# A change to a kernel

A Trainium2 kernel in Tile. Each change is traced through the code before it is run; then its result is given, and at the end why.

## The inputs

From the reference program:

~~~python
D_MODEL = 4096
BATCH = 1
SEQ = 256
DEPTH = 1
MEM_LEN = 256
SWA_HEADS = 16
SWA_KV_HEADS = 4
SWA_HEAD_DIM = 128
WINDOW = 128
BLOCK = 128
M_HEADS = 4
M_QK_DIM = 128
M_V_DIM = 256
M_CHUNK = 128
CONV_WIDTH = 4
X_HEADS = 4
X_HEAD_DIM = 256
NUM_BUCKETS = 32
MAX_DISTANCE = 128
SWA_W = SWA_HEADS * SWA_HEAD_DIM
SWA_KV_W = SWA_KV_HEADS * SWA_HEAD_DIM
M_QK_W = M_HEADS * M_QK_DIM
M_V_W = M_HEADS * M_V_DIM
X_W = X_HEADS * X_HEAD_DIM
MIX_W = SWA_W + M_V_W + X_W
IN_SPLITS = (
    SWA_W, SWA_KV_W, SWA_KV_W, SWA_W,
    M_QK_W, M_QK_W, M_V_W, M_HEADS, M_HEADS, M_V_W, M_V_W,
    X_W, X_W,
)
IN_W = sum(IN_SPLITS)
DEEPNORM_ALPHA = (2.0 * DEPTH) ** 0.25
DEEPNORM_BETA = (8.0 * DEPTH) ** -0.25
LN_EPS = 1e-5
HEAD_NORM_EPS = 1e-6
kernel_name = "hymba_swa_mlstm_memxattn_deepnorm"
_first_inputs = setup_inputs
_narrow_inputs = setup_inputs
~~~

The reference program's inputs, by name, type and shape:

~~~text
x: float32 [1, 256, 4096]
mem: float32 [1, 256, 4096]
w_in: float32 [4096, 11272]
conv_w: float32 [4, 1024]
conv_b: float32 [1024]
b_i: float32 [4]
b_f: float32 [4]
m_norm_g: float32 [1024]
rel_bias: float32 [32, 16]
sinks: float32 [16]
w_mem_kv: float32 [4096, 2048]
w_out: float32 [4096, 4096]
ln_g: float32 [4096]
ln_b: float32 [4096]
~~~

## The kernel

This version passes the check below.

~~~python
import math
from collections import deque
from contextlib import ExitStack
from functools import partial
import concourse.bass as bass
import concourse.tile as tile
from concourse import mybir
from concourse._compat import with_exitstack
F32 = mybir.dt.float32
F32R = mybir.dt.float32r
AF = mybir.ActivationFunctionType
ALU = mybir.AluOpType
AX = mybir.AxisListType
P = 128
D = 4096
T = 256
KT = D // P
NEG = -1.0e30
ALPHA = 2.0 ** 0.25
LN_EPS = 1e-5
HEAD_NORM_EPS = 1e-6
LOOK = 2
HELD = 8
WARM = 2
QS = 128 ** -0.5
XS = 256 ** -0.5
A_Q, A_K, A_V, A_Z = 0, 2048, 2560, 3072
M_Q, M_K, M_V, M_I, M_F, M_O, M_Z = 5120, 5632, 6144, 7168, 7172, 7176, 8200
C_Q, C_Z = 9224, 10248
K_ORDER = list(range(16, 24)) + list(range(24, 32)) + list(range(0, 16))
@with_exitstack
def hybrid_layer(ctx, tc, t, out):
    nc = tc.nc
    PSUM = bass.MemoryType.PSUM
    const = ctx.enter_context(tc.tile_pool(name="const", bufs=1))
    unit = ctx.enter_context(tc.tile_pool(name="unit", bufs=34))
    raws = ctx.enter_context(tc.tile_pool(name="raws", bufs=4))
    his = ctx.enter_context(tc.tile_pool(name="his", bufs=3))
    los = ctx.enter_context(tc.tile_pool(name="los", bufs=3))
    half = ctx.enter_context(tc.tile_pool(name="half", bufs=6))
    quarter = ctx.enter_context(tc.tile_pool(name="quarter", bufs=6))
    small = ctx.enter_context(tc.tile_pool(name="small", bufs=2))
    dram = ctx.enter_context(tc.tile_pool(name="dram", bufs=1, space=bass.MemoryType.DRAM))
    acc = ctx.enter_context(tc.tile_pool(name="acc", bufs=4, space=PSUM))
    att = ctx.enter_context(tc.tile_pool(name="att", bufs=4, space=PSUM))
    def U(name, shape=(P, 4, 256), dt=F32):
        return unit.tile(list(shape), dt, name=name, tag="u")
    def H(name, shape=(P, 2, 256), dt=F32):
        return half.tile(list(shape), dt, name=name, tag="h")
    def Q(name, shape=(P, T), dt=F32):
        return quarter.tile(list(shape), dt, name=name, tag="q")
    def psum(name, shape):
        tl = att.tile([P, 512], F32, name=name, tag="att")
        n = 1
        for s in shape[1:]:
            n *= s
        v = tl[: shape[0], :n]
        if len(shape) == 3:
            v = v.rearrange("p (a b) -> p a b", a=shape[1])
        elif len(shape) == 4:
            v = v.rearrange("p (a b c) -> p a b c", a=shape[1], b=shape[2])
        return v
    wr, wc, wv = t["w_rows"], t["w_cols"], t["w_mv"]
    stream, ready, stages = deque(), deque(), deque()
    clock = [0, 0]
    behind = [None]
    def split(hi, lo, raw):
        nc.scalar.copy(hi, raw)
        nc.vector.tensor_tensor(lo, raw, hi.bitcast(F32), op=ALU.subtract)
    def raw_tile():
        return raws.tile([P, 1024], F32, name="raw", tag="raw")
    def act_tile(c):
        return U(f"act{c}", (P, 2, 2, 256), F32R)
    def load_act(src, dst, c):
        raw = raw_tile()
        nc.sync.dma_start(raw, src[:, c * 1024:(c + 1) * 1024])
        for u in range(2):
            a = act_tile(u)
            split(a[:, :, 0], a[:, :, 1],
                  raw[:, u * 512:(u + 1) * 512].rearrange("p (a b) -> p a b", a=2))
            dst.append(a)
    def w_tiles(pool):
        if pool == "unit":
            return [U(nm, (P, 1024), F32R) for nm in ("hiu", "lou")]
        return [his.tile([P, 1024], F32R, name="hi", tag="hi"),
                los.tile([P, 1024], F32R, name="lo", tag="lo")]
    def load_w(src, shape, pool=""):
        n = shape[0] * shape[1]
        hi, lo = w_tiles(pool)
        raw = raw_tile()
        nc.sync.dma_start(raw[:, :n], src)
        split(hi[:, :n], lo[:, :n], raw[:, :n])
        return [v[:, :n].rearrange("p (a b) -> p a b", a=shape[0]) for v in (hi, lo)]
    def load_first(act, dst, w):
        ra, rw = raw_tile(), raw_tile()
        hi, lo = w_tiles("")
        a = [act_tile(0), act_tile(1)]
        for k in range(4):
            r = ra[:, k * 256:(k + 1) * 256]
            nc.sync.dma_start(r, act[:, k * 256:(k + 1) * 256])
            split(a[k // 2][:, k % 2, 0], a[k // 2][:, k % 2, 1], r)
            if k < 2:
                s = slice(k * 512, (k + 1) * 512)
                nc.sync.dma_start(rw[:, s], w[:, s])
                split(hi[:, s], lo[:, s], rw[:, s])
        dst.extend(a)
        ready.append([v.rearrange("p (a b) -> p a b", a=2) for v in (hi, lo)])
    def fetch(look=LOOK):
        while stream and len(ready) <= look:
            item = stream.popleft()
            if item[0] == "act":
                load_act(*item[1:])
            elif item[0] == "first":
                load_first(*item[1:])
            else:
                ready.append(load_w(*item[1:]))
        return ready.popleft()
    def later(fn, gap=2):
        stages.append((fn, gap, clock[0]))
    def pump():
        clock[0] += 1
        while stages and clock[0] >= stages[0][1] + max(stages[0][2], clock[1]):
            clock[1] = clock[0]
            with tc.issue_after(behind[0].ins):
                stages.popleft()[0]()
    def flush():
        while stages:
            stages.popleft()[0]()
    def act_of(act, k):
        a = act[k // 2]
        return a[:, k % 2, 0], a[:, k % 2, 1]
    def mm3(o, xhl, w, kk, tok, cols, first, last):
        xh, xl = xhl
        wh, wl = w[0][:, kk, cols], w[1][:, kk, cols]
        nc.tensor.matmul(o, xh[:, tok], wh, start=first, stop=False)
        nc.tensor.matmul(o, xh[:, tok], wl, start=False, stop=False)
        behind[0] = nc.tensor.matmul(o, xl[:, tok], wh, start=False, stop=last)
    tiles = [slice(0, P), slice(P, T)]
    def rows_tiles():
        return [acc.tile([P, 512], F32, name=f"rows{i}", tag="acc") for i in range(2)]
    def rows_block(get, ncol):
        ps = rows_tiles()
        for g in range(16):
            w = fetch()
            for kk in range(2):
                n = 2 * g + kk
                for i in range(2):
                    mm3(ps[i][:, :ncol], get(n), w, kk, tiles[i], slice(0, ncol), n == 0, n == KT - 1)
            pump()
        return ps
    def cols_block(act, out):
        ps = acc.tile([P, 2, T], F32, name="cols", tag="acc")
        for g in range(4):
            wh, wl = fetch()
            for kk in range(8):
                k = 8 * g + kk
                a = act[k // 2][:, k % 2]
                nc.tensor.matmul(ps, wh[:, kk], a, start=(k == 0), stop=False)
                behind[0] = nc.tensor.matmul(ps[:, 0], wl[:, kk], a[:, 0], start=False, stop=(k == KT - 1))
            pump()
        low = Q("low")
        nc.scalar.copy(low, ps[:, 1])
        nc.vector.tensor_tensor(out, ps[:, 0], low, op=ALU.add)
        return out
    mem, x = [], []
    mem_k, x_k = partial(act_of, mem), partial(act_of, x)
    def plan_rows(b, n=1):
        stream.extend(("w", wr[bb, g], (2, 512)) for bb in range(b, b + n) for g in range(16))
    def plan_cols(b, n):
        stream.extend(("w", wc[bb, g], (8, P)) for bb in range(b, b + n) for g in range(4))
    stream.append(("first", t["memT"], mem, wr[0, 0]))
    for g in range(1, 16):
        if g % 2 == 0:
            stream.append(("act", t["memT"], mem, g // 2))
        stream.append(("w", wr[0, g], (2, 512)))
    plan_rows(1)
    for j in range(8):
        for g in range(4):
            stream.append(("w", wc[j, g], (8, P)))
            if g == (1 if j == 7 else 0):
                stream.append(("act", t["xT"], x, j))
    plan_cols(8, 8)
    stream.extend(("w", wv[b, g], (2, 344)) for b in range(3) for g in range(16))
    plan_cols(16, 8)
    plan_rows(2, 4)
    plan_cols(24, 4)
    plan_rows(6)
    plan_cols(28, 40)
    plan_rows(7, 7)
    stream.extend(("w", wr[14, g], (2, 512), "unit" if g >= 11 else "") for g in range(16))
    idle = H("idle", (P, 512))
    nc.vector.memset(idle, 0.0)
    ips = psum("idle_ps", (P, 512))
    for _ in range(WARM):
        nc.tensor.matmul(ips, idle[:, :P], idle, start=True, stop=True)
    memv = [[U(f"memv{i}{v}", (P, 1024), F32R) for v in "hl"] for i in range(2)]
    for b in range(2):
        ps = rows_block(mem_k, 512)
        for i in range(2):
            split(*[v[:, b * 512:(b + 1) * 512] for v in memv[i]], ps[i])
    def cload(name, shape, src):
        c = const.tile(list(shape), F32, name=name)
        nc.gpsimd.dma_start(c, src)
        return c
    ident = cload("ident", (P, P), t["ident"])
    causal = cload("causal", (P, P), t["causal"])
    sel = cload("sel", (4, 4, P), t["sel"])
    sink = cload("sink", (P, 16), t["sinks"].partition_broadcast(P))
    convw = cload("convw", (P, 8, 4), t["conv_w"])
    convb = cload("convb", (P, 8), t["conv_b"])
    bi, bf = cload("bi", (4, 1), t["b_i"]), cload("bf", (4, 1), t["b_f"])
    buck = cload("buck", (33, 384), t["buckets"])
    rb = const.tile([33, 16], F32, name="rb")
    nc.gpsimd.dma_start(rb[:32], t["rel_bias"])
    nc.gpsimd.dma_start(rb[32:33], t["neg"])
    ones4 = const.tile([4, P], F32, name="ones4")
    nc.vector.memset(ones4, 1.0)
    bias_d = const.tile([16, 384], F32, name="bias_d")
    bias_dram = [dram.tile([4, P, 384], F32, name=f"bias_dram{g}") for g in range(4)]
    def bias_stage():
        ps = psum("bias_ps", (16, 384))
        nc.tensor.matmul(ps, rb, buck, start=True, stop=True)
        nc.scalar.copy(bias_d, ps)
    def bias_spread(g):
        nc.gpsimd.dma_start(bias_dram[g], bias_d[4 * g:4 * g + 4].unsqueeze(1).to_broadcast([4, P, 384]))
    later(bias_stage)
    for g in range(4):
        later(partial(bias_spread, g), 8)
    def load_bias(g):
        b = U(f"bias{g}")
        src = bass.AP(bias_dram[g].tensor, bias_dram[g].offset + 127,
                      [[383, P], [P * 384, 4], [1, 256]])
        nc.gpsimd.dma_start(b, src)
        return b
    def pair(name, n=4, w=T):
        return [U(f"{name}{v}", (P, n, w), F32R) for v in "hl"]
    def product3(o, lhs, rhs, first=True, last=True):
        nc.tensor.matmul(o, lhs[0], rhs[0], start=first, stop=False)
        nc.tensor.matmul(o, lhs[0], rhs[1], start=False, stop=False)
        nc.tensor.matmul(o, lhs[1], rhs[0], start=False, stop=last)
    memk = [pair(f"memk{i}") for i in range(2)]
    def cols_split(act, dst, j):
        z = cols_block(act, Q("z"))
        split(dst[0][:, j], dst[1][:, j], z)
    for j in range(8):
        cols_split(mem, memk[j // 4], j % 4)
    cq = [pair(f"cq{i}") for i in range(2)]
    co = [U(f"co{i}") for i in range(2)]
    def cross_head(h):
        p, pT = H("c_p"), [H(f"c_pT{v}", dt=F32R) for v in "hl"]
        def scores():
            sc = psum("c_sc", (P, 2, 256))
            for i in range(2):
                for d in range(2):
                    j = 2 * h + d
                    product3(sc[:, i], [v[:, j % 4, i * P:(i + 1) * P] for v in cq[j // 4]],
                             [v[:, j % 4] for v in memk[j // 4]], d == 0, d == 1)
            nm = small.tile([P, 2], F32, name="c_nm")
            nc.vector.tensor_reduce(nm, sc, axis=AX.X, op=ALU.max, negate=True)
            nc.vector.tensor_scalar_mul(nm, nm, XS)
            ssum = small.tile([P, 2], F32, name="c_sum")
            for i in range(2):
                nc.scalar.activation(p[:, i], sc[:, i], AF.Exp, bias=nm[:, i:i + 1], scale=XS,
                                     accum_out=ssum[:, i:i + 1])
            rs = small.tile([P, 2], F32, name="c_rs")
            nc.vector.reciprocal(rs, ssum)
            for i in range(2):
                nc.vector.tensor_scalar_mul(p[:, i], p[:, i], rs[:, i:i + 1])
        def turn():
            tp = psum("c_tp", (P, 2, 2, P))
            for m in range(2):
                for i in range(2):
                    nc.tensor.transpose(tp[:, m, i], p[:, i, m * P:(m + 1) * P], ident)
            split(*[v.rearrange("p a b -> p (a b)") for v in pT], tp.rearrange("p a b c -> p (a b c)"))
        def values():
            o = psum("c_o", (P, 2, 256))
            for d in range(2):
                s = slice(h * 256 + d * P, h * 256 + (d + 1) * P)
                for m in range(2):
                    product3(o[:, d], [v[:, s] for v in memv[m]], [v[:, m] for v in pT], m == 0, m == 1)
            nc.vector.tensor_copy(co[h // 2][:, (h % 2) * 2:(h % 2) * 2 + 2], o)
        later(scores)
        later(turn)
        later(values)
    for j in range(8):
        cols_split(x, cq[j // 4], j % 4)
        if j % 2:
            cross_head(j // 2)
    vext = [U(f"vext{i}", (P, 4, 257)) for i in range(2)]
    gate = [small.tile([P, 8], F32, name=f"gate{i}", bufs=1) for i in range(2)]
    for i in range(2):
        nc.gpsimd.memset(vext[i][:, :, 256:257], 1.0)
    for b in range(3):
        ps = rows_block(x_k, 344)
        lo, hi = b * 344, (b + 1) * 344
        for i in range(2):
            for h in range(4):
                s, e = max(lo, h * 256), min(hi, (h + 1) * 256)
                if s < e:
                    nc.scalar.copy(vext[i][:, h, s - h * 256:e - h * 256], ps[i][:, s - lo:e - lo])
            if b == 2:
                nc.vector.tensor_copy(gate[i], ps[i][:, 336:344])
    g4_units = []
    def g4(name, n=T):
        if n == 1:
            return small.tile([4, 1], F32, name=name, bufs=1)
        k = len(g4_units)
        g4_units.append(U(f"g4_{k // 4}", (4, 4, T)) if k % 4 == 0 else g4_units[k - k % 4])
        return g4_units[k][:, k % 4, :n]
    ig, fg, cc, rr = g4("ig"), g4("fg"), g4("cc"), g4("rr")
    bc, cm, en, mt = g4("bc"), g4("cm"), g4("en"), g4("mt")
    af, ef, uf, lnu = g4("af"), g4("ef"), g4("uf"), g4("lnu")
    ru, logf, inter = g4("ru"), g4("logf"), g4("inter")
    ga, wst, win = small.tile([4, P], F32, name="ga", bufs=1), g4("wst", P), \
        small.tile([4, P], F32, name="win", bufs=1)
    mloc, mnew, nmnew = g4("mloc", 1), g4("mnew", 1), g4("nmnew", 1)
    gcol = small.tile([P, 5, 4], F32, name="gcol", bufs=1)
    dec = U("dec", (P, 4, 2, P))
    def gates_turn():
        gps = psum("g_ps", (4, 2, T))
        for i in range(2):
            for k in range(2):
                nc.tensor.matmul(gps[:, k, i * P:(i + 1) * P], gate[i][:, 4 * k:4 * k + 4], ident,
                                 start=True, stop=True)
        nc.vector.tensor_scalar_add(ig, gps[:, 0], bi)
        nc.vector.tensor_scalar_add(fg, gps[:, 1], bf)
        nc.vector.scalar_tensor_tensor(af, fg, -1.0, fg, op0=ALU.mult, op1=ALU.max)
        nc.scalar.activation(ef, af, AF.Exp, scale=-1.0)
    def gates_u():
        nc.vector.tensor_scalar_add(uf, ef, 1.0)
        nc.scalar.activation(lnu, uf, AF.Ln)
        nc.vector.reciprocal(ru, uf)
        nc.vector.scalar_tensor_tensor(af, uf, 1.0, ef, op0=ALU.subtract, op1=ALU.subtract)
        nc.vector.tensor_tensor(af, af, ru, op=ALU.mult)
    def gates_log():
        nc.vector.tensor_tensor(lnu, lnu, af, op=ALU.subtract)
        nc.vector.scalar_tensor_tensor(logf, fg, 0.0, lnu, op0=ALU.min, op1=ALU.subtract)
        for c in range(2):
            s = slice(c * P, (c + 1) * P)
            nc.vector.tensor_tensor_scan(bc[:, s], ones4, logf[:, s], 0.0, op0=ALU.mult, op1=ALU.add)
        nc.vector.tensor_tensor(cc, ig, bc, op=ALU.subtract)
    def gates_max():
        for c in range(2):
            s = slice(c * P, (c + 1) * P)
            nc.vector.tensor_tensor_scan(cm[:, s], ones4, cc[:, s], -3.0e38, op0=ALU.mult, op1=ALU.max)
        nc.vector.tensor_scalar_add(ga, cc[:, :P], bc[:, P - 1:P])
        nc.vector.tensor_reduce(mloc, ga, axis=AX.X, op=ALU.max)
        nc.vector.tensor_tensor(mnew, mloc, bc[:, P - 1:P], op=ALU.max)
        nc.vector.tensor_scalar_mul(nmnew, mnew, -1.0)
        nc.scalar.activation(wst, ga, AF.Exp, bias=nmnew)
    def gates_exp():
        nc.vector.tensor_copy(inter[:, :P], bc[:, :P])
        nc.vector.tensor_scalar_add(inter[:, P:], bc[:, P:], mnew)
        nc.vector.tensor_tensor(mt, bc, cm, op=ALU.add)
        nc.vector.tensor_tensor(mt, mt, inter, op=ALU.max)
        nc.vector.tensor_tensor(rr, bc, mt, op=ALU.subtract)
        nc.vector.tensor_tensor(win, inter[:, P:], mt[:, P:], op=ALU.subtract)
        nc.scalar.activation(win, win, AF.Exp)
        nc.scalar.activation(en, mt, AF.Exp, scale=-1.0)
    def gates_cols():
        ps = psum("gcol", (P, 5, 4))
        for n, src in enumerate((cc[:, :P], cc[:, P:], en[:, :P], en[:, P:], wst)):
            nc.tensor.matmul(ps[:, n], src, ident[:4, :4], start=True, stop=True)
        nc.vector.tensor_copy(gcol, ps)
    def decay(hp):
        ps = psum("dec_ps", (P, 2, 256))
        for j in range(2):
            nc.tensor.matmul(ps[:, j], sel[:, 2 * hp + j], rr, start=True, stop=True)
        nc.vector.tensor_tensor(
            dec[:, 2 * hp:2 * hp + 2].rearrange("p a b c -> p (a b) c"),
            ps.rearrange("p a (b c) -> p (a b) c", b=2),
            causal.unsqueeze(1).to_broadcast([P, 4, P]), op=ALU.add)
        for h in (2 * hp, 2 * hp + 1):
            for c in range(2):
                nc.scalar.activation(dec[:, h, c], dec[:, h, c], AF.Exp, bias=gcol[:, c, h:h + 1])
    for fn in (gates_turn, gates_u, gates_log, gates_max, gates_exp, gates_cols):
        later(fn, 1)
    for hp in range(2):
        later(partial(decay, hp), 1)
    mq, mk = U("mq"), U("mk")
    for j in range(8):
        xp = Q("xp", (P, 259))
        nc.gpsimd.memset(xp[:, :3], 0.0)
        cols_block(x, xp[:, 3:])
        y = Q("conv")
        nc.vector.tensor_scalar_mul(y, xp[:, 3:259], convw[:, j, 3:4])
        for i in range(3):
            nc.vector.scalar_tensor_tensor(y, xp[:, i:i + T], convw[:, j, i:i + 1], y,
                                           op0=ALU.mult, op1=ALU.add)
        if j < 4:
            nc.scalar.activation(mq[:, j], y, AF.Silu, bias=convb[:, j:j + 1])
        else:
            nc.scalar.activation(y, y, AF.Silu, bias=convb[:, j:j + 1])
            nc.vector.tensor_scalar_mul(mk[:, j - 4], y, QS)
    kt = H("kt", (P, 4, P))
    state = U("state", (P, 4, 257))
    qw = H("qw", (P, 4, P))
    def keys_turn():
        ps = psum("kt_ps", (P, 4, P))
        for h in range(4):
            nc.tensor.transpose(ps[:, h], mk[:, h, :P], ident)
        nc.scalar.copy(kt, ps)
    def state_of(h):
        wvx = Q("wvx", (P, 257))
        nc.vector.tensor_scalar_mul(wvx, vext[0][:, h], gcol[:, 4, h:h + 1])
        def product():
            ps = psum("st_ps", (P, 257))
            nc.tensor.matmul(ps, kt[:, h], wvx, start=True, stop=True)
            nc.scalar.copy(state[:, h], ps)
        return product
    def states(hp):
        fns = [state_of(2 * hp), state_of(2 * hp + 1)]
        stages.appendleft((lambda: [f() for f in fns], 1, clock[0]))
    def weigh_queries():
        ps = psum("wi_ps", (P, 4, P))
        for h in range(4):
            nc.tensor.matmul(ps[:, h], sel[:, h], win, start=True, stop=True)
        nc.vector.tensor_tensor(qw, ps, mq[:, :, P:], op=ALU.mult)
    def m_scores(hp):
        ps = psum("ms_ps", (P, 2, 2, P))
        for j in range(2):
            for c in range(2):
                s = slice(c * P, (c + 1) * P)
                nc.tensor.matmul(ps[:, j, c], mk[:, 2 * hp + j, s], mq[:, 2 * hp + j, s],
                                 start=True, stop=True)
        dv = dec[:, 2 * hp:2 * hp + 2].rearrange("p a b c -> p (a b c)")
        nc.vector.tensor_tensor(dv, ps.rearrange("p a b c -> p (a b c)"), dv, op=ALU.mult)
    later(keys_turn)
    for hp in range(2):
        later(partial(states, hp), 1)
    later(weigh_queries)
    for hp in range(2):
        later(partial(m_scores, hp), 1)
    mo = [U(f"mo{i}") for i in range(2)]
    for b in range(2):
        ps = rows_block(x_k, 512)
        for i in range(2):
            nc.scalar.activation(mo[i][:, 2 * b:2 * b + 2], ps[i].rearrange("p (a b) -> p a b", a=2),
                                 AF.Sigmoid)
    flush()
    mng = U("mng")
    nc.gpsimd.dma_start(mng.rearrange("p a b -> p (a b)"), t["m_norm_g"].partition_broadcast(P))
    mvs = small.tile([P, 2, 2, 2, 2], F32, name="mvs", bufs=1)
    def m_head(i, h):
        ps = psum("mh_ps", (P, 257))
        nc.tensor.matmul(ps, dec[:, h, i], vext[i][:, h], start=True, stop=(i == 0))
        if i == 1:
            nc.tensor.matmul(ps, qw[:, h], state[:, h], start=False, stop=True)
        den = small.tile([P, 1], F32, name="den")
        nc.vector.tensor_scalar(den, ps[:, 256:257], -1.0, gcol[:, 2 + i, h:h + 1],
                                op0=ALU.mult, op1=ALU.max)
        nc.vector.tensor_tensor(den, ps[:, 256:257], den, op=ALU.max)
        nc.vector.reciprocal(den, den)
        nc.vector.scalar_tensor_tensor(mo[i][:, h], ps[:, :256], den, mo[i][:, h],
                                       op0=ALU.mult, op1=ALU.mult)
        st = small.tile([P, 6], F32, name="st")
        nc.vector.bn_stats(st, mo[i][:, h])
        nc.vector.bn_aggr(mvs[:, h // 2, h % 2, i], st)
    def m_norm(hp):
        rstd = rsqrt(nc, small, mvs[:, hp, :, :, 1], HEAD_NORM_EPS, (P, 2, 2))
        for h in (2 * hp, 2 * hp + 1):
            for i in range(2):
                nc.vector.tensor_scalar(mo[i][:, h], mo[i][:, h], mvs[:, hp, h % 2, i, 0:1],
                                        rstd[:, h % 2, i:i + 1], op0=ALU.subtract, op1=ALU.mult)
    mixh, mixl = [None] * 8, [None] * 8
    def mix_unit(c):
        mixh[c], mixl[c] = U(f"mixh{c}", dt=F32R), U(f"mixl{c}", dt=F32R)
    for hp in range(2):
        for h in (2 * hp, 2 * hp + 1):
            for i in range(2):
                later(partial(m_head, i, h), 2 if hp == 0 else 1)
        later(partial(m_norm, hp), 1)
    def m_mix(b, i, z):
        tp = psum("mt_ps", (P, 4, P))
        zf = z.rearrange("p a b -> p (a b)")
        for q in range(4):
            nc.tensor.transpose(tp[:, q], zf[:, q * P:(q + 1) * P], ident)
        hv = mixh[4 + b][:, :, i * P:(i + 1) * P]
        nc.scalar.copy(hv, tp)
        nc.vector.tensor_tensor(mixl[4 + b][:, :, i * P:(i + 1) * P], tp, hv.bitcast(F32),
                                op=ALU.subtract)
    def m_gate(b, ps, i):
        if i == 0:
            mix_unit(4 + b)
        z = H("mz")
        nc.scalar.activation(z, ps[i].rearrange("p (a b) -> p a b", a=2), AF.Silu)
        nc.vector.tensor_tensor(z, z, mng[:, 2 * b:2 * b + 2], op=ALU.mult)
        nc.vector.tensor_tensor(z, z, mo[i][:, 2 * b:2 * b + 2], op=ALU.mult)
        later(partial(m_mix, b, i, z))
    for b in range(2):
        ps = rows_block(x_k, 512)
        for i in range(2):
            later(partial(m_gate, b, ps, i), 1)
    ak = U("ak")
    for j in range(4):
        cols_block(x, ak[:, j])
    flush()
    av = pair("av", 2, 512)
    ps = rows_block(x_k, 512)
    for i in range(2):
        split(av[0][:, i], av[1][:, i], ps[i])
    ao = [None] * 4
    def swa_group(g, aq, bias):
        t0, t1 = H("t0", (P, 4, P)), U("t1")
        pT = [U(f"a_pT{v}", (P, 2, 512), F32R) for v in "hl"]
        pT0 = [H(f"a_pT0{v}", (P, 512), F32R) for v in "hl"]
        nm, se, ssum = (small.tile([P, 2, 4], F32, name=n) for n in ("a_nm", "a_se", "a_sum"))
        def scores():
            ps = psum("a_s0", (P, 4, P))
            for h in range(4):
                nc.tensor.matmul(ps[:, h], aq[:, h, :P], ak[:, g, :P], start=True, stop=True)
            nc.vector.scalar_tensor_tensor(t0, ps, QS, bias[:, :, P:], op0=ALU.mult, op1=ALU.add)
            for hp in range(2):
                ps = psum("a_s1", (P, 2, 256))
                for j in range(2):
                    nc.tensor.matmul(ps[:, j], aq[:, 2 * hp + j, P:], ak[:, g], start=True, stop=True)
                nc.vector.scalar_tensor_tensor(t1[:, 2 * hp:2 * hp + 2], ps, QS,
                                               bias[:, 2 * hp:2 * hp + 2], op0=ALU.mult, op1=ALU.add)
        def exps():
            nc.vector.tensor_reduce(nm[:, 0], t0, axis=AX.X, op=ALU.max, negate=True)
            nc.vector.tensor_reduce(nm[:, 1], t1, axis=AX.X, op=ALU.max, negate=True)
            sk = sink[:, 4 * g:4 * g + 4].unsqueeze(1).to_broadcast([P, 2, 4])
            nc.vector.scalar_tensor_tensor(nm, sk, -1.0, nm, op0=ALU.mult, op1=ALU.min)
            nc.vector.tensor_tensor(se, nm, sk, op=ALU.add)
            nc.scalar.activation(se, se, AF.Exp)
            for h in range(4):
                nc.scalar.activation(t0[:, h], t0[:, h], AF.Exp, bias=nm[:, 0, h:h + 1],
                                     accum_out=ssum[:, 0, h:h + 1])
        def exps1():
            for h in range(4):
                nc.scalar.activation(t1[:, h], t1[:, h], AF.Exp, bias=nm[:, 1, h:h + 1],
                                     accum_out=ssum[:, 1, h:h + 1])
        def norm():
            nc.vector.tensor_tensor(ssum, ssum, se, op=ALU.add)
            nc.vector.reciprocal(ssum, ssum)
            for n, tt in enumerate((t0, t1)):
                for h in range(4):
                    nc.vector.tensor_scalar_mul(tt[:, h], tt[:, h], ssum[:, n, h:h + 1])
        def turn():
            for src, dst in ((t0, pT0), (t1[:, :, :P], [v[:, 0] for v in pT]),
                             (t1[:, :, P:], [v[:, 1] for v in pT])):
                tp = psum("a_tp", (P, 4, P))
                for h in range(4):
                    nc.tensor.transpose(tp[:, h], src[:, h], ident)
                split(*dst, tp.rearrange("p a b -> p (a b)"))
        def values():
            o = ao[g] = U(f"ao{g}")
            vs = [[v[:, kt_, g * P:(g + 1) * P] for v in av] for kt_ in range(2)]
            ps = psum("a_o", (P, 512))
            product3(ps, vs[0], pT0)
            nc.scalar.copy(o[:, :, :P], ps.rearrange("p (a b) -> p a b", a=4))
            ps = psum("a_o", (P, 512))
            for kt_ in range(2):
                product3(ps, vs[kt_], [v[:, kt_] for v in pT], kt_ == 0, kt_ == 1)
            nc.vector.tensor_copy(o[:, :, P:], ps.rearrange("p (a b) -> p a b", a=4))
        for fn, gap in ((scores, 2), (exps, 1), (exps1, 1), (norm, 1), (turn, 1), (values, 2)):
            later(fn, gap)
    for g in range(4):
        bias = load_bias(g)
        aq = U("aq")
        for j in range(4):
            cols_block(x, aq[:, j])
        swa_group(g, aq, bias)
    def gated(o, c, q):
        y = cols_block(x, Q("y"))
        z = Q("z")
        nc.scalar.activation(z, y, AF.Silu)
        nc.vector.tensor_tensor(z, z, o, op=ALU.mult)
        split(mixh[c][:, q], mixl[c][:, q], z)
    for j in range(8):
        if j % 4 == 0:
            mix_unit(6 + j // 4)
        gated(co[j // 4][:, j % 4], 6 + j // 4, j % 4)
    flush()
    for j in range(16):
        if j % 4 == 0:
            mix_unit(j // 4)
        gated(ao[j // 4][:, j % 4], j // 4, j % 4)
    lng, lnb = [], []
    for c in range(4):
        for lst, nm_ in ((lng, "ln_g"), (lnb, "ln_b")):
            u = U(f"{nm_}{c}", (P, 1024))
            nc.gpsimd.dma_start(u, t[nm_][c * 1024:(c + 1) * 1024].partition_broadcast(P))
            lst.append(u)
    def mix_k(n):
        k = K_ORDER[n]
        return mixh[k // 4][:, k % 4], mixl[k // 4][:, k % 4]
    gbs = [H(f"gb{b}", (97, 512), F32R) for b in range(6)]
    gbq = [[Q(f"gb{b}{q}", (97, 256), F32R) for q in range(2)] for b in (6, 7)]
    def gain_rows(b):
        for q in range(2):
            s = slice((b % 2) * 512 + q * 256, (b % 2) * 512 + (q + 1) * 256)
            d = gbs[b][:, q * 256:(q + 1) * 256] if b < 6 else gbq[b - 6][q]
            g, v = lng[b // 2][:, s], lnb[b // 2][:, s]
            nc.scalar.copy(d[:64], g[:64])
            nc.vector.tensor_tensor(d[32:64], g[32:64], d[32:64].bitcast(F32), op=ALU.subtract)
            nc.scalar.copy(d[64:97], v[64:97])
            nc.vector.tensor_tensor(d[96:97], v[96:97], d[96:97].bitcast(F32), op=ALU.subtract)
    cols97 = []
    for i in range(2):
        col = small.tile([P, 97], F32, name=f"col{i}", bufs=1)
        nc.gpsimd.memset(col, 0.0)
        nc.gpsimd.memset(col[:, 64:65], 1.0)
        nc.gpsimd.memset(col[:, 96:97], 1.0)
        cols97.append(col)
    res = []
    stats = [small.tile([P, 8 + i, 6], F32, name=f"stats{i}", bufs=1) for i in range(2)]
    def residual(b, ps, i):
        r = res[b][:, i]
        nc.vector.scalar_tensor_tensor(r, r, ALPHA, ps[i], op0=ALU.mult, op1=ALU.add)
        nc.vector.bn_stats(stats[i][:, b], r)
    def gain(b, i=slice(0, 2)):
        r = res[b][:, i]
        g = lng[b // 2][:, (b % 2) * 512:(b % 2) * 512 + 512]
        if i == slice(0, 2):
            g = g.unsqueeze(1).to_broadcast([P, 2, 512])
        nc.vector.tensor_tensor(r, r, g, op=ALU.mult)
    def load_res(b):
        r = U(f"r{b}", (P, 2, 512))
        nc.sync.dma_start(r.rearrange("p a b -> p (a b)"), t["x_res"][b])
        res.append(r)
    def moments(i):
        mv = small.tile([P, 2], F32, name="mvo")
        nc.vector.bn_aggr(mv, stats[i].rearrange("p a b -> p (a b)"))
        rstd = rsqrt(nc, small, mv[:, 1:2], LN_EPS)
        nb = small.tile([P, 1], F32, name="nb")
        nc.vector.scalar_tensor_tensor(nb, mv[:, 0:1], -1.0, rstd, op0=ALU.mult, op1=ALU.mult)
        nbh = small.tile([P, 1], F32R, name="nbh")
        nc.vector.tensor_copy(nbh, nb)
        col = cols97[i]
        nbf = nbh.bitcast(F32)
        nc.vector.tensor_copy(col[:, 0:33:32], nbf.to_broadcast([P, 2]))
        nc.vector.tensor_scalar(col[:, 1:34:32], nb.to_broadcast([P, 2]), nbf, None, op0=ALU.subtract)
        return rstd, col
    def row_of(col):
        ps = psum("row_ps", (97, P))
        nc.tensor.transpose(ps, col, ident)
        row = small.tile([97, P], F32R, name="row")
        nc.vector.tensor_copy(row, ps)
        return row
    def normed(b, i, rstd, row):
        ps = psum("ln_ps", (P, 512))
        if b < 6:
            nc.tensor.matmul(ps, row, gbs[b], start=True, stop=True)
        else:
            for q in range(2):
                nc.tensor.matmul(ps[:, q * 256:(q + 1) * 256], row, gbq[b - 6][q], start=True, stop=True)
        r = res[b][:, i]
        nc.vector.scalar_tensor_tensor(r, r, rstd, ps, op0=ALU.mult, op1=ALU.add)
        store(b, i)
    def store(b, i):
        nc.sync.dma_start(out[i * P:(i + 1) * P, b * 512:(b + 1) * 512], res[b][:, i])
    for b in range(7):
        load_res(b)
        if b:
            later(partial(gain_rows, b - 1), 4)
        if b == 6:
            later(partial(gain_rows, 6), 4)
            later(partial(gain_rows, 7), 4)
        ps = rows_block(mix_k, 512)
        for i in range(2):
            residual(b, ps, i)
        gain(b)
    load_res(7)
    ps0 = acc.tile([P, 512], F32, name="last0", tag="acc")
    ps1 = [acc.tile([P, 256], F32, name=f"last1{q}", tag="acc") for q in range(2)]
    halves = [slice(0, 256), slice(256, 512)]
    held = []
    for g in range(16):
        w = fetch()
        for kk in range(2):
            n = 2 * g + kk
            mm3(ps0, mix_k(n), w, kk, tiles[0], slice(0, 512), n == 0, n == KT - 1)
            if g < 16 - HELD:
                for q in range(2):
                    mm3(ps1[q], mix_k(n), w, kk, tiles[1], halves[q], n == 0, False)
        if g >= 16 - HELD:
            held.append((g, w))
    residual(7, [ps0], 0)
    gain(7, 0)
    rstd, col = moments(0)
    done = 0
    for q in range(2):
        for g, w in held:
            for kk in range(2):
                n = 2 * g + kk
                mm3(ps1[q], mix_k(n), w, kk, tiles[1], halves[q], False, n == KT - 1)
            if q:
                if done == 0:
                    row = row_of(col)
                while done < 8 and done < 3 + g - held[0][0]:
                    normed(done, 0, rstd, row)
                    done += 1
    with tc.high_priority():
        r = res[7][:, 1]
        for q in range(2):
            s = halves[q]
            nc.vector.scalar_tensor_tensor(r[:, s], r[:, s], ALPHA, ps1[q], op0=ALU.mult, op1=ALU.add)
            nc.vector.bn_stats(stats[1][:, 7 + q], r[:, s])
        rstd, col = moments(1)
        row = row_of(col)
        gain(7, 1)
    for b in range(8):
        normed(b, 1, rstd, row)
def rsqrt(nc, pool, var, eps, shape=(P, 1)):
    v, y, w = (pool.tile(list(shape), F32, name=n) for n in ("rs_v", "rs_y", "rs_w"))
    nc.vector.tensor_scalar_add(v, var, eps)
    nc.scalar.activation(y, v, AF.Sqrt)
    nc.vector.reciprocal(y, y)
    if shape == (P, 1):
        nc.vector.scalar_tensor_tensor(w, y, y, v, op0=ALU.mult, op1=ALU.mult)
    else:
        nc.vector.tensor_tensor(w, y, y, op=ALU.mult)
        nc.vector.tensor_tensor(w, w, v, op=ALU.mult)
    nc.vector.tensor_scalar(w, w, -0.5, 1.5, op0=ALU.mult, op1=ALU.add)
    nc.vector.tensor_tensor(y, y, w, op=ALU.mult)
    return y
def _buckets():
    import numpy as np
    one = np.zeros((33, 384), np.float32)
    for u in range(384):
        dist = 255 - u
        if not 0 <= dist < 128:
            one[32, u] = 1.0
            continue
        if dist < 16:
            b = dist
        else:
            b = 16 + int(np.float32(math.log(dist / 16.0)) / np.float32(math.log(8.0)) * np.float32(16))
        one[min(b, 31), u] = 1.0
    return one
def _layout(a):
    import numpy as np
    a = {k: np.asarray(v) for k, v in a.items()}
    w_in, w_kv, w_out = a["w_in"], a["w_mem_kv"], a["w_out"]
    def rows(w, width):
        n = w.shape[1] // width
        return w.reshape(16, 2, P, n, width).transpose(3, 0, 2, 1, 4).reshape(n, 16, P, 2 * width)
    def cols(w):
        n = w.shape[1] // P
        return w.reshape(4, 8, P, n, P).transpose(3, 0, 2, 1, 4).reshape(n, 4, P, 1024)
    wo = w_out.reshape(KT, P, D)[K_ORDER].reshape(D, D)
    xm = a["x"][0]
    d = {}
    d["w_rows"] = np.concatenate([
        rows(w_kv[:, 1024:], 512), rows(w_in[:, M_O:M_O + 1024], 512), rows(w_in[:, M_Z:M_Z + 1024], 512),
        rows(w_in[:, A_V:A_V + 512], 512), rows(wo, 512)])
    d["w_cols"] = np.concatenate([
        cols(w_kv[:, :1024]), cols(w_in[:, C_Q:C_Q + 1024]), cols(w_in[:, M_Q:M_Q + 1024]),
        cols(w_in[:, A_K:A_K + 512]), cols(w_in[:, A_Q:A_Q + 2048]), cols(w_in[:, C_Z:C_Z + 1024]),
        cols(w_in[:, A_Z:A_Z + 2048])])
    d["w_mv"] = rows(w_in[:, M_V:M_V + 1032], 344)
    for name, v in (("xT", xm), ("memT", a["mem"][0])):
        d[name] = v.T.reshape(KT, P, T).transpose(1, 0, 2).reshape(P, KT * T)
    d["x_res"] = xm.reshape(2, P, 8, 512).transpose(2, 1, 0, 3).reshape(8, P, 1024)
    d["conv_w"] = a["conv_w"].reshape(4, 8, P).transpose(2, 1, 0)
    d["conv_b"] = a["conv_b"].reshape(8, P).T
    d["b_i"], d["b_f"] = a["b_i"].reshape(4, 1), a["b_f"].reshape(4, 1)
    for name in ("m_norm_g", "rel_bias", "sinks", "ln_g", "ln_b"):
        d[name] = a[name]
    d["ident"] = np.eye(P, dtype=np.float32)
    d["causal"] = np.where(np.arange(P)[:, None] > np.arange(P)[None, :], np.float32(NEG), np.float32(0))
    d["sel"] = np.repeat(np.eye(4, dtype=np.float32)[:, :, None], P, axis=2)
    d["buckets"] = _buckets()
    d["neg"] = np.full((1, 16), NEG, np.float32)
    return {k: np.ascontiguousarray(v) for k, v in d.items()}
def kernel(**inputs):
    import concourse.bacc as bacc
    from concourse.bass_utils import run_bass_kernel_spmd
    nc = bacc.Bacc("TRN2", target_bir_lowering=False, num_devices=1)
    arrays, aps = {}, {}
    for name, a in _layout(inputs).items():
        arrays[f"in_{name}"] = a
        aps[name] = nc.dram_tensor(f"in_{name}", a.shape, mybir.dt.from_np(a.dtype), kind="ExternalInput").ap()
    out = nc.dram_tensor("out_y", (T, D), F32, kind="ExternalOutput").ap()
    with tile.TileContext(nc, schedule_with_timeline_sim=True) as tc:
        hybrid_layer(tc, aps, out)
    r = run_bass_kernel_spmd(nc, [arrays], core_ids=[0])
    return r.results[0]["out_y"].reshape(1, T, D)
~~~

## The check

Each version is built for the chip and then run in the instruction-level simulator with its race detector on. The run must end, and the outputs must be finite and agree with the reference within bounds. A version can fail by a data race, a semaphore race, a deadlock, NaN or inf, wrong values, a read of memory that it has not written, or a refusal by the build. The simulator fills memory that was never written with NaN and refuses most reads of bytes that still belong to an earlier tile. Tile gives a tile its slot at its first write; tiles of one tag take their slots in the order in which the code first writes them, while other ready work may be reordered; a deadlock over slots is found when the kernel is built.

## Change 1, to the kernel above

~~~diff
--- before.py
+++ after.py
@@ -63,7 +63,6 @@
     wr, wc, wv = t["w_rows"], t["w_cols"], t["w_mv"]
     stream, ready, stages = deque(), deque(), deque()
     clock = [0, 0]
-    behind = [None]
     def split(hi, lo, raw):
         nc.scalar.copy(hi, raw)
         nc.vector.tensor_tensor(lo, raw, hi.bitcast(F32), op=ALU.subtract)
@@ -121,8 +120,7 @@
         clock[0] += 1
         while stages and clock[0] >= stages[0][1] + max(stages[0][2], clock[1]):
             clock[1] = clock[0]
-            with tc.issue_after(behind[0].ins):
-                stages.popleft()[0]()
+            stages.popleft()[0]()
     def flush():
         while stages:
             stages.popleft()[0]()
@@ -134,7 +132,7 @@
         wh, wl = w[0][:, kk, cols], w[1][:, kk, cols]
         nc.tensor.matmul(o, xh[:, tok], wh, start=first, stop=False)
         nc.tensor.matmul(o, xh[:, tok], wl, start=False, stop=False)
-        behind[0] = nc.tensor.matmul(o, xl[:, tok], wh, start=False, stop=last)
+        nc.tensor.matmul(o, xl[:, tok], wh, start=False, stop=last)
     tiles = [slice(0, P), slice(P, T)]
     def rows_tiles():
         return [acc.tile([P, 512], F32, name=f"rows{i}", tag="acc") for i in range(2)]
@@ -156,7 +154,7 @@
                 k = 8 * g + kk
                 a = act[k // 2][:, k % 2]
                 nc.tensor.matmul(ps, wh[:, kk], a, start=(k == 0), stop=False)
-                behind[0] = nc.tensor.matmul(ps[:, 0], wl[:, kk], a[:, 0], start=False, stop=(k == KT - 1))
+                nc.tensor.matmul(ps[:, 0], wl[:, kk], a[:, 0], start=False, stop=(k == KT - 1))
             pump()
         low = Q("low")
         nc.scalar.copy(low, ps[:, 1])
@@ -177,8 +175,10 @@
     for j in range(8):
         for g in range(4):
             stream.append(("w", wc[j, g], (8, P)))
-            if g == (1 if j == 7 else 0):
+            if j < 5 and g == 0:
                 stream.append(("act", t["xT"], x, j))
+            if j == 7 and g > 0:
+                stream.append(("act", t["xT"], x, 4 + g))
     plan_cols(8, 8)
     stream.extend(("w", wv[b, g], (2, 344)) for b in range(3) for g in range(16))
     plan_cols(16, 8)
@@ -691,7 +691,7 @@
                 while done < 8 and done < 3 + g - held[0][0]:
                     normed(done, 0, rstd, row)
                     done += 1
-    with tc.high_priority():
+    if True:
         r = res[7][:, 1]
         for q in range(2):
             s = halves[q]
@@ -702,6 +702,14 @@
         gain(7, 1)
     for b in range(8):
         normed(b, 1, rstd, row)
+    in_order(tc)
+def in_order(tc):
+    last = {}
+    edge = mybir.DependencyInfo(mybir.DependencyClass.NoSync, mybir.DependencyReason.DATA)
+    for i in list(tc.nc.cur_bb.bb.instructions):
+        if i.engine in last:
+            tc.add_manual_dep(i, last[i.engine], edge, reason="order")
+        last[i.engine] = i.name
 def rsqrt(nc, pool, var, eps, shape=(P, 1)):
     v, y, w = (pool.tile(list(shape), F32, name=n) for n in ("rs_v", "rs_y", "rs_w"))
     nc.vector.tensor_scalar_add(v, var, eps)
@@ -773,7 +781,7 @@
         arrays[f"in_{name}"] = a
         aps[name] = nc.dram_tensor(f"in_{name}", a.shape, mybir.dt.from_np(a.dtype), kind="ExternalInput").ap()
     out = nc.dram_tensor("out_y", (T, D), F32, kind="ExternalOutput").ap()
-    with tile.TileContext(nc, schedule_with_timeline_sim=True) as tc:
+    with tile.TileContext(nc) as tc:
         hybrid_layer(tc, aps, out)
     r = run_bass_kernel_spmd(nc, [arrays], core_ids=[0])
     return r.results[0]["out_y"].reshape(1, T, D)
~~~

### Trace

1. Hunks in order.
 - `behind = [None]` and its two assignments go; `pump` runs stages without `tc.issue_after`. Only issue order is altered, no buffer.
 - The plan for `t["xT"]` changes: `if j < 5 and g == 0` streams chunks 0 to 4, and `if j == 7 and g > 0` streams chunk `4 + g`. This touches pools `raws` and `unit` (tag "u", 34 slots) and list `x`.
 - `tc.high_priority()` becomes `if True:`. Order only.
 - New `in_order(tc)` adds a NoSync edge from every instruction to the one before it on its engine.
 - `TileContext(nc)` drops the timeline-sim option.

2. Leftover names. `behind` was read only in `pump` and written in `mm3` and `cols_block`; all three are edited, so no use is left. `mybir` is imported at the top, and `in_order` is a module function called after definition time. `tc.nc` is used already. The inner workings of `cur_bb` and `add_manual_dep` are not printed.

3. Edge direction. `tc.add_manual_dep(i, last[i.engine], ...)` has the later instruction as source and the earlier one's name as target. The removed `issue_after` also drew its edges from traced instructions to the earlier one. All edges therefore follow code order, and data edges follow it too, so they alone form no cycle. What remains is a cycle through slots: each engine is now strictly in code order, so a first write that waits for a slot blocks everything later on its engine.

4. Does `x` still get its chunks in order and in time? Chunks 0..4 come at j = 0..4; at j = 7, g = 1, 2, 3 gives 5, 6, 7. `load_act` appends two tiles per chunk, so `x` has 16 in the right order. `fetch` keeps three weights: the call for weight n pulls everything up to weight n+2. Chunk 7 lies between w(7,3) and w(8,0), so it is pulled at the call for (7,2), before `cols_block(x, ...)` starts. Values are unchanged.

5. Tag "u" up to block 7. `mem` takes 16, `memv` 4: 20. Chunk 0 of `xT` is pulled at the last fetch of the second rows block. Chunk 4 lies between w(4,0) and w(4,1), pulled at the call for (3,3): 16 + 4 + 2 (`memk[0]`) + 10 = 32. `memk[1]` is first written at the end of block 4: 34. Exactly full, and nothing else of the tag is written before block 7 (`load_bias` comes much later).

6. Chunk 5 lies between w(7,1) and w(7,2), so it is pulled at the call for (7,0), before the matmuls of that group in code. It needs slots 35 and 36. Is that a deadlock? `nc.scalar.copy(hi, raw)` for it stalls the Scalar queue, and the Vector subtract behind it stalls too. The slots come from `mem` tiles 0..3, whose last readers are group (7,0): `a = act[k // 2][:, k % 2]` with k = 0..7. Those matmuls need w(7,0), split at the call for (6,2), and a slot of `acc`: four buffers, one per block, and block 6's evacuation precedes the stalled copy. Nothing on TensorE before them waits on anything later than chunk 5's copy. TensorE proceeds, four slots are freed, and chunk 5 takes two.

7. Chunk 6 is pulled at the call for (7,1), after group (7,0) in code: the other two slots. Chunk 7 is pulled at the call for (7,2), after group (7,1) frees `mem` 4..7. At the old placing, chunk 5 would have been pulled during j = 4 or 5 with `mem` wholly live and later readers' weights behind the stalled copy; the new placing avoids that.

8. Tag "u" afterwards, in code order. `memv` 4 + `memk` 4 + `x` 16 + `cq` 4 + `co` 2 + `vext` 2 = 32. Stages queued with `later` run in FIFO order, so `gates_turn` follows the last `values`, which frees 12. Then 20 + 4 gate units + `dec` + `mq`, `mk` = 27, `state` 28, `mo` 30. After `flush()`: 25 with `mng`, `mix` 4 makes 29, `ak` 30. Sliding window: base 25 (`x`, `co`, `mix`, `ak`, `av`). With group 3's stages: `turn` has `x` 16, `co` 2, `mix` 6, `av` 2, `ao` 3, `t1` 1, `pT` 2 = 32. Gated part: peak 33 at `mix_unit(3)`. None reaches 35.

9. The end: 16 `mix` + 8 gains + 8 residuals would be 32, and ten unit weight tiles follow. They start at fetch(9) of the last block. By then `gain_rows` has freed all `lnb`, `gain` has freed `lng[0..2]`, and groups 0..7, done for both halves, have freed `mix` units 4..7 (8 tiles). That leaves 16 - 8 + 1 + 8 + 10 = 27.

10. Other tags under strict order. `hi`/`lo`: at fetch(n) weights n, n+1, n+2 live, three slots; groups 8, 9, 10 hold all three at the end while 11..15 use "unit". `raw`: dead after its split. "h": `qw` plus four `mz` is 5, and later `gbs` is 6 of 6 with all earlier dead. "q": `xp`, `low`, `conv` is 3; `gbq` 4 comes alone. "acc": the second `m_gate` block's tiles make 4 of 4 while the first pair waits; `m_gate` for it is pumped inside that block (14 pumps of stages before it fit in the first block's 16). The last block takes 3 after `residual(6)`. `att` tiles die within their stages. `rs_y` holds at most the two final `rstd`.

11. Could a NoSync edge lose a wait? The Trainium skill's VectorE page says same-engine queue order does not make a read after write safe, so a data edge between neighbours, such as `nc.vector.reciprocal(y, y)` before the next Vector op, must keep its own wait. The new call adds an edge; whether an equal pair merges or replaces is not in the printed lines, and nothing printed removes the data edge.

12. PSUM groups: stage matmuls go to `att` banks, apart from open groups in `acc`. The Trainium skill's PSUM page makes `first_mm` clear a bank's bits; `cols_block` opens its bank once at k = 0, and code order keeps that. Bias: `bias_spread` and `load_bias` keep their order on the GpSimd queue with other instructions between; the DRAM dependency is the tracked one.

13. Weighing. No fault was met. The riskiest new access is chunk 5's first write with all 34 slots held; it closes on group (7,0) of `nc.tensor.matmul(ps, wh[:, kk], a, ...)`, whose weights are loaded earlier. What remains is the builder's handling of the bulk edges, where a deadlock would be the likelier failure. The forecast is that the version passes.

Verdict before the run: it passes the check (chance of passing: 84 in 100).

### Result

The version passed the check.

## Why change 1 passed

A near version deadlocked:

~~~text
DeadlockException: Deadlock detected!
Tile memk1h_808 (needed by I-1328, InstTensorCopy from kernel.py::68) is waiting for a slot of tag 'u' of pool 'unit' (bufs=34); all of that tag's slots are held by act0_102, act0_1090, act0_1193, act0_1297, act0_130, act0_174, act0_218, act0_262, act0_306, act0_350, act0_394, act0_750, act0_883, act0_986, act1_103, act1_1093, act1_1196, act1_1300, act1_133, act1_177, act1_221, act1_265, act1_309, act1_353, act1_397, act1_753, act1_886, act1_989, memk0h_806, memk0l_807, memv0h_92, memv0l_93, memv1h_94, memv1l_95.
If the tiles on a line above must be live at the same time, raise bufs= for their tag or give some of them another tag.
[cut]
~~~

From that version to this one (the hunks that bear on the fault; 5 others are left out):

~~~diff
--- before.py
+++ after.py
@@ -178,6 +176,8 @@
         for g in range(4):
             stream.append(("w", wc[j, g], (8, P)))
-            if g == (1 if j == 7 else 0):
+            if j < 5 and g == 0:
                 stream.append(("act", t["xT"], x, j))
+            if j == 7 and g > 0:
+                stream.append(("act", t["xT"], x, 4 + g))
     plan_cols(8, 8)
     stream.extend(("w", wv[b, g], (2, 344)) for b in range(3) for g in range(16))
@@ -703,4 +703,12 @@
     for b in range(8):
         normed(b, 1, rstd, row)
+    in_order(tc)
+def in_order(tc):
+    last = {}
+    edge = mybir.DependencyInfo(mybir.DependencyClass.NoSync, mybir.DependencyReason.DATA)
+    for i in list(tc.nc.cur_bb.bb.instructions):
+        if i.engine in last:
+            tc.add_manual_dep(i, last[i.engine], edge, reason="order")
+        last[i.engine] = i.name
 def rsqrt(nc, pool, var, eps, shape=(P, 1)):
     v, y, w = (pool.tile(list(shape), F32, name=n) for n in ("rs_v", "rs_y", "rs_w"))
@@ -774,5 +782,5 @@
         aps[name] = nc.dram_tensor(f"in_{name}", a.shape, mybir.dt.from_np(a.dtype), kind="ExternalInput").ap()
     out = nc.dram_tensor("out_y", (T, D), F32, kind="ExternalOutput").ap()
-    with tile.TileContext(nc, linearize=True) as tc:
+    with tile.TileContext(nc) as tc:
         hybrid_layer(tc, aps, out)
     r = run_bass_kernel_spmd(nc, [arrays], core_ids=[0])
~~~

With 34 slots of tag "u" and each engine held to code order by `in_order`, the easiest break is `memk[1]`, first written at the end of block j = 4. `if j < 5 and g == 0` lets only five chunks (ten `x` tiles) in before it: 16 `mem` + 4 `memv` + 2 `memk[0]` + 10 = 32, and `memk[1]` makes 34. Chunk 5 is pulled at the fetch of group (7,0). Its copy may wait, but the matmuls of that group depend on nothing behind it, and they release four `mem` tiles.

The near version kept `if g == (1 if j == 7 else 0):`, so chunk 5 was pulled at the fetch of (4,3), before block 4's result was split. Its message lists 28 `act` tiles (16 + 12), 4 `memv` and 2 `memk0`, with `memk1h_808` waiting at I-1328, likely `nc.scalar.copy(hi, raw)`. Under `linearize=True`, likely full code order, block 7's matmuls, the last `mem` readers, came behind that copy.

The original kernel has the same placing. What likely protected it is reordering: blocks 5 to 7 could run while `memk[1]` waited. The rule comes from the message and the stated slot order.

The trace in hindsight. The forecast was right. Step 5 decided it, with "Exactly full" at 34; step 6 closed chunk 5. False in step 7: "the stalled copy", meaning chunk 5's; that later weights queue behind a stalled copy at the old placing is right, but that copy is `memk[1]`'s. In the near version chunk 5 was not the stalled tile: with 32 held it took the last two slots, and the message names `memk1h_808`. The pull is at (4,3), so j = 4 of "j = 4 or 5". The counts of steps 8 and 9 (33 at `mix_unit(3)`, 27 at the end) recount the same. Steps 2, 3 and 11 rested partly on the unseen builder; the pass settles for this program that the bulk edges build and run. It settles nothing about timing on a chip (not run).

To carry over. When a change pins instructions to code order, recount each tag at every first write with the prefetch distance included, and check that the last readers of the held tiles depend on nothing queued behind the write that needs their slot.
